# A change to a kernel

A Trainium2 kernel in raw Bass. Each change is traced through the code before it is run; then its result is given, and at the end why.

## The inputs

From the reference program:

~~~python
D_MODEL = 1024
BATCH = 1
SEQ = 256
DEPTH = 2
DEC_BATCH = 8
DEC_SEQ = 4
PAST_LEN = 2048
PAGE_SIZE = 128
CHUNK = 128
N_GROUPS_A = 8
D_A = 1024
GROUP_A = D_A // N_GROUPS_A
D_B = 1024
CONV_W = 3
D_PLE = 256
N_KEYS = 128
N_EXPERTS = N_KEYS * N_KEYS
PEER_HEADS = 8
D_QUERY = 256
D_HALF = D_QUERY // 2
TOPK = 16
PEER_BLOCK = 256
EPS = 1e-6
D_IN = 2 * D_A + 3 * D_B + 2 * D_MODEL
kernel_name = 'hybrid_gmlp_shortconv_peer_decoder_step'
_drawn_inputs = setup_inputs
def setup_inputs(seed: int = 0) -> dict:
    key = jax.random.key(seed)
    ks = jax.random.split(key, 32)
    f32 = jnp.float32
    nrm = lambda k, s, sc: (jax.random.normal(k, s, f32) * sc).astype(f32)
    gain = lambda k, s: 1.0 + 0.02 * jax.random.normal(k, s, f32)
    return {
        'x_prompt': nrm(ks[0], (BATCH, SEQ, D_MODEL), 1.0),
        'x_sample': nrm(ks[1], (DEC_BATCH, DEC_SEQ, D_MODEL), 1.0),
        'state_conv': nrm(ks[2], (DEPTH, DEC_BATCH, CONV_W - 1, D_B), 1.0),
        'p_prompt': nrm(ks[3], (DEPTH, BATCH, SEQ, D_PLE), 1.0),
        'p_sample': nrm(ks[4], (DEPTH, DEC_BATCH, DEC_SEQ, D_PLE), 1.0),
        'ln1': gain(ks[5], (DEPTH, D_MODEL)),
        'w_in': nrm(ks[6], (DEPTH, D_MODEL, D_IN), D_MODEL ** -0.5),
        'ln_v': gain(ks[7], (DEPTH, D_A)),
        'w_s': nrm(ks[8], (DEPTH, N_GROUPS_A, CHUNK, CHUNK), CHUNK ** -0.5),
        'b_s': gain(ks[9], (DEPTH, N_GROUPS_A, CHUNK)),
        'conv_w': nrm(ks[10], (DEPTH, CONV_W, D_B), CONV_W ** -0.5),
        'w_a': nrm(ks[11], (DEPTH, D_A, D_MODEL), D_A ** -0.5),
        'w_b': nrm(ks[12], (DEPTH, D_B, D_MODEL), D_B ** -0.5),
        'w_o': nrm(ks[13], (DEPTH, D_MODEL, D_MODEL), D_MODEL ** -0.5),
        'ln2': gain(ks[14], (DEPTH, D_MODEL)),
        'w_q': nrm(ks[15], (DEPTH, D_MODEL, PEER_HEADS * D_QUERY), D_MODEL ** -0.5),
        'k1': nrm(ks[16], (DEPTH, N_KEYS, D_HALF), D_HALF ** -0.5),
        'k2': nrm(ks[17], (DEPTH, N_KEYS, D_HALF), D_HALF ** -0.5),
        'u_tab': nrm(ks[18], (DEPTH, N_EXPERTS, D_MODEL), D_MODEL ** -0.5),
        'v_tab': nrm(ks[19], (DEPTH, N_EXPERTS, D_MODEL), PEER_HEADS ** -0.5),
        'ln3': gain(ks[20], (DEPTH, D_MODEL)),
        'w_pg': nrm(ks[21], (DEPTH, D_MODEL, D_MODEL), D_MODEL ** -0.5),
        'w_ple': nrm(ks[22], (DEPTH, D_PLE, D_MODEL), D_PLE ** -0.5),
        'ln_f': gain(ks[23], (D_MODEL,)),
    }
def setup_inputs(seed=0):
    import zlib
    import numpy as np
    out = dict(_drawn_inputs(seed))
    spreads = {}
    factors = {'ln3': 19.532, 'ln_f': 8.435}
    for name, (base, spread) in spreads.items():
        noise = np.random.default_rng([zlib.crc32(name.encode()), seed]).standard_normal(out[name].shape)
        drawn = base * np.exp(spread * noise) if base else spread * noise
        out[name] = __import__('jax').numpy.asarray(drawn.astype(out[name].dtype))
    for name, factor in factors.items():
        out[name] = (out[name] * factor).astype(out[name].dtype)
    return out
~~~

## The kernel

This version passes the check below. Parts that the changes do not touch are left out, as marked.

~~~python
import concourse.bass as bass
from concourse import mybir
from contextlib import ExitStack
P = 128
DEPTH = 2
D = 1024
C = D // P
SEQ, DEC_B, DEC_S = 256, 8, 4
DEC = DEC_B * DEC_S
T = SEQ + DEC
CHUNK = 128
GROUPS = 8
HEADS = 8
KEYS = 128
TOPK = 16
D_PLE = 256
CP = D_PLE // P
EPS = 1e-6
TT = 96
NT = T // TT
ROUTES = NT * HEADS
EXT = 2 + SEQ + DEC_B * (2 + DEC_S)
SEGS = ["v", "u", "c", "x", "b", "ga", "gb"]
Q_IN = 0
Q_A = 14
Q_B = 16
Q_O = 18
Q_Q = 20
Q_U = 24
Q_V = Q_U + KEYS // 4
Q_PG = Q_V + KEYS // 4
Q_PLE = Q_PG + 2
QUADS = Q_PLE + 1
UNITS = 4 * QUADS
U_TOP = 12
U_ONLY = 2
U_MIX = KEYS // 4 - U_TOP - U_ONLY
E_MIX = 4 * (U_TOP + U_ONLY)
EVACS = UNITS - KEYS
NORMS = 4
PREPS = 7
F32 = mybir.dt.float32
F32R = mybir.dt.float32r
U32 = mybir.dt.uint32
ALU = mybir.AluOpType
ACT = mybir.ActivationFunctionType
AX = mybir.AxisListType
LOWEST = -3.0e38
def hybrid_trunk(nc, stream, x_in, pe_in, conv_in, gains_in, ws_in, ws_blk_in, bias_in, keys_in,
                 y_out, conv_out, v_out):
    ctx = ExitStack()
    with ctx:
        def sb(name, shape, dt, where=ctx):
            return where.enter_context(nc.sbuf_tensor(name, shape, dt))
        def sem(name):
            return ctx.enter_context(nc.semaphore(name))
        raw = sb("raw", [P, 4, D], F32)
        w_hi = sb("w_hi", [P, 2, D], F32R)
        w_lo = sb("w_lo", [P, 2, D], F32R)
        h_hi = sb("h_hi", [P, C, T], F32R)
        h_lo = sb("h_lo", [P, C, T], F32R)
        gains = sb("gains", [P, DEPTH, 8, C], F32)
        iota = sb("iota", [P, P], F32)
        ident = sb("ident", [P, P], F32)
        ones = sb("ones", [P, P], F32)
        eps = sb("eps", [P, 1], F32)
        routeT = sb("routeT", [P, 3, T], F32)
        hot1 = sb("hot1", [P, 4, P], F32)
        hot2 = sb("hot2", [P, 4, P], F32)
        act_u = sb("act_u", [P, 2, T], F32)
# ... lines 71 to 84 left out
        after = sb("after", [P, C, 2 + 2 * DEC_B], F32, mixer)
        mixer.close()
        routing = ExitStack()
        scores = sb("scores", [TT, ROUTES, 2, KEYS], F32, routing)
        row = sb("row", [TT, 2, KEYS], F32, routing)
        top = sb("top", [TT, TOPK], F32, routing)
        cut = sb("cut", [TT, 2, KEYS], F32, routing)
        cand = sb("cand", [TT, TOPK, TOPK], F32, routing)
        cand2 = sb("cand2", [TT, TOPK, TOPK], F32, routing)
        hit = sb("hit", [TT, 2, TOPK, TOPK], F32, routing)
        best = sb("best", [TT, 2, TOPK], F32, routing)
        besti = sb("besti", [TT, 2, TOPK], U32, routing)
        bestf = sb("bestf", [TT, 2, TOPK], F32, routing)
        pick = sb("pick", [TT, TOPK], U32, routing)
        pick2 = sb("pick2", [TT, 2, TOPK], U32, routing)
        pickf = sb("pickf", [TT, 2, TOPK], F32, routing)
        route = sb("route", [TT, 3, ROUTES, TOPK], F32, routing)
        total = sb("total", [TT, ROUTES], F32, routing)
        keys = sb("keys", [P, 2, KEYS], F32, routing)
        routing.close()
        front.close()
        mat = sb("mat", [P, KEYS, T], F32)
        sq = ext[:, :, 0:T]
        ps = ctx.enter_context(nc.psum_tensor("ps", [P, 8, 512], F32))
        x_keep = nc.dram_tensor("x_keep", (P, C * T), F32, kind="Internal").ap()
        raw_in = [sem(f"raw_in{j}") for j in range(4)]
        hi = sem("hi")
        lo = sem("lo")
        mm = sem("mm")
        evac = sem("evac")
        passed = sem("passed")
# ... lines 116 to 125 left out
        back = sem("back")
# ... lines 127 to 134 left out
        mix_ok = sem("mix_ok")
# ... lines 136 to 140 left out
        s_used = sem("s_used")
# ... lines 142 to 146 left out
        ex_ok = sem("ex_ok")
        rt_w = sem("rt_w")
        rT_ok = sem("rT_ok")
        rT_in = sem("rT_in")
        one_ok = sem("one_ok")
        hot_ok = sem("hot_ok")
        g_ok = sem("g_ok")
        g_used = sem("g_used")
        au_used = sem("au_used")
        m_hi = sem("m_hi")
        m_lo = sem("m_lo")
        block = ctx.enter_context(nc.Block())
        def flat(ap):
            return ap.rearrange("p a b -> p (a b)")
        def sample(ap):
            return ap.rearrange("p c (b s) -> p c b s", b=DEC_B)
        def unit_ap(tensor, k):
            return tensor[:, bass.ds(k, 1), :].rearrange("p o n -> p (o n)")
        @block.sync
        def _(sp):
            quads = stream.rearrange("(q j) p n -> j q p n", j=4)
            for j in range(4):
                sp.dma_start(raw[:, j, :], quads[j, 0]).then_inc(raw_in[j], 16)
            with sp.Fori(1, DEPTH * QUADS) as q:
                free = [sp.snap(q * 4 + (j - 3)) for j in range(4)]
                for j in range(4):
                    src = quads[j][bass.ds(q, 1)].rearrange("o p n -> (o p) n")
                    sp.wait_ge(lo, free[j])
                    sp.dma_start(raw[:, j, :], src).then_inc(raw_in[j], 16)
        @block.gpsimd
        def _(pool):
            pool.dma_start(gains[:, :, :, :], gains_in).then_inc(gains_got, 16)
            pool.dma_start(x[:, :, :], x_in).then_inc(x_got, 16)
            pool.iota(iota[:, :], [[1, P]], base=0, channel_multiplier=0,
                      allow_small_or_imprecise_dtypes=True).then_inc(const_pool, 1)
            pool.wait_ge(const_dve, 3)
            pool.affine_select(ident[:, :], ident[:, :], [[-1, P]], ALU.is_equal, 0.0, base=0,
                               channel_multiplier=1).then_inc(const_pool, 1)
            with pool.Fori(0, DEPTH) as L:
# ... lines 186 to 189 left out
                pool.dma_start(ws[:, :, :], ws_in[bass.ds(L, 1)].rearrange("o p g t -> (o p) g t")
                               ).then_inc(mixw_got, 16)
                pool.dma_start(bias[:, :, :], bias_in[bass.ds(L, 1)]).then_inc(mixw_got, 16)
                pool.dma_start(prev[:, :, :, :].rearrange("p c b s -> p (c b s)"),
                               conv_in[bass.ds(L, 1)].rearrange("o p c b s -> (o p) (c b s)")
# ... lines 195 to 211 left out
                pool.sem_inc(passed, 1)
                pool.dma_start(conv_out[bass.ds(L, 1)].rearrange("o p c s -> (o p) (c s)"),
                               flat(after[:, :, :])).then_inc(out_c, 16)
                pool.wait_ge(s_used, L * GROUPS + GROUPS)
                pool.sem_inc(passed, 1)
                pool.dma_start(keys[:, :, :], keys_in[bass.ds(L, 1)].rearrange("o p h k -> (o p) h k")
                               ).then_inc(keys_got, 16)
                pool.wait_ge(x_new, L * 3 + 2)
                pool.sem_inc(passed, 1)
                pool.dma_start(x_keep, flat(x[:, :, :])).then_inc(kept, 16)
                pool.wait_ge(rT_in, L + 1)
                pool.sem_inc(passed, 1)
                pool.memset(mat[:, E_MIX:KEYS, :], 1.0).then_inc(one_ok, 1)
                pool.wait_ge(m_lo, L * KEYS + KEYS)
                pool.sem_inc(passed, 1)
                pool.dma_start(flat(x[:, :, :]), x_keep).then_inc(back, 16)
                pool.dma_start(z[:, 0:CP, :], pe_in[bass.ds(L, 1)].rearrange("o p c t -> (o p) c t")
                               ).then_inc(pe_got, 16)
# ... lines 230 to 236 left out
        def _(act):
            for _ in range(4):
                act.nop().then_inc(evac, 1)
            act.wait_ge(const_dve, 3)
            act.wait_ge(x_got, 16)
            with act.Fori(0, DEPTH) as L:
                q0 = act.snap(L * QUADS)
                u0 = act.snap(L * UNITS)
                def split(q, j):
                    act.wait_ge(raw_in[j], (q0 + q) * 16 + 16)
                    act.activation(w_hi[:, j % 2, :], raw[:, j, :], ACT.Copy).then_inc(hi, 1)
                def step(q, j, last=False):
                    act.wait_ge(mm, u0 + q * 4 + (j + 1))
                    if not last:
                        split(q + (j + 2) // 4, (j + 2) % 4)
                def segment(q_first, quads, evacuate):
                    with act.Fori(0, quads) as i:
                        for j in range(4):
                            step(i + q_first, j)
                            evacuate(i, j).then_inc(evac, 1)
                def squares(n, src):
                    act.activation(sq, src, ACT.Square).then_inc(sq_ok, 1)
                def mean_root(n):
                    act.wait_ge(ss_ok, L * NORMS + n)
                    act.activation(root[:, :], ps[:, 4, 0:T], ACT.Sqrt, bias=eps[:, 0:1],
                                   scale=1.0 / D).then_inc(rt_ok, 1)
                def upper(dst, src):
                    act.activation(dst, src, ACT.Copy).then_inc(op_hi, 1)
                def to_z(first, func):
                    def evacuate(i, j):
                        return act.activation(unit_ap(z, i * 4 + (first + j)), ps[:, j, 0:T], func)
                    return evacuate
# ... lines 269 to 296 left out
                segment(Q_B, 2, to_z(16, ACT.Copy))
                act.wait_ge(mix_ok, L + 1)
                upper(h_hi[:, :, :], t_op[:, :, :])
                segment(Q_O, 2, to_z(24, ACT.Copy))
# ... lines 301 to 307 left out
                for g in range(ROUTES // 2):
                    act.wait_ge(sc_ok, L * (ROUTES // 2) + (g + 1))
                    act.activation(scores[:, 2 * g:2 * g + 2, :, :].rearrange("p a b k -> p (a b k)"),
                                   ps[0:TT, 4 + g % 4, :], ACT.Copy).then_inc(sc_in, 1)
                def to_mat(i, j):
                    return act.activation(unit_ap(mat, i * 4 + j), ps[:, j, 0:T], ACT.Gelu_apprx_tanh)
                act.wait_ge(kept, L * 16 + 16)
                segment(Q_U, U_TOP, to_mat)
                act.wait_ge(top_ok, L + 1)
                act.activation(route[:, 2, :, :].rearrange("p r k -> p (r k)"),
                               route[:, 2, :, :].rearrange("p r k -> p (r k)"), ACT.Exp).then_inc(ex_ok, 1)
                def to_mat2(i, j):
                    return act.activation(unit_ap(mat, i * 4 + (4 * U_TOP + j)), ps[:, j, 0:T],
                                          ACT.Gelu_apprx_tanh)
                segment(Q_U + U_TOP, U_ONLY, to_mat2)
                with act.Fori(0, U_MIX) as i:
                    for j in range(4):
                        step(i + (Q_U + U_TOP + U_ONLY), j)
                        act.wait_ge(au_used, L * (4 * U_MIX) + i * 4 + (j + 1))
                        act.activation(act_u[:, j % 2, :], ps[:, j, 0:T], ACT.Gelu_apprx_tanh).then_inc(evac, 1)
                def mat_upper(e, j):
                    act.activation(h_hi[:, j, :], unit_ap(mat, e), ACT.Copy).then_inc(m_hi, 1)
                act.wait_ge(au_used, L * (4 * U_MIX) + (4 * U_MIX + 2))
                act.wait_ge(g_used, L * (T // 4) + (T // 4 + 2))
                mat_upper(0, 0)
                mat_upper(1, 1)
                with act.Fori(0, KEYS // 4 - 1) as i:
# ... lines 335 to 349 left out
                for j in range(4):
                    step(Q_PLE, j, last=(j >= 2))
                    for k in range(2):
                        a = act.activation(z[:, 16 + 2 * j + k, :], ps[:, (2 * j + k) % 4, 0:T], ACT.Copy)
                    a.then_inc(evac, 1)
            act.wait_ge(x_new, DEPTH * 3 + 1)
            act.activation(sq, x[:, :, :], ACT.Square).then_inc(sq_ok, 1)
            act.wait_ge(ss_ok, DEPTH * NORMS + 1)
            act.activation(root[:, :], ps[:, 4, 0:T], ACT.Sqrt, bias=eps[:, 0:1], scale=1.0 / D).then_inc(rt_ok, 1)
        @block.vector
        def _(dve):
            dve.memset(ones[:, :], 1.0).then_inc(const_dve, 1)
            dve.memset(ident[:, :], 1.0).then_inc(const_dve, 1)
            dve.memset(eps[:, :], EPS).then_inc(const_dve, 1)
            for _ in range(2):
# ... lines 365 to 370 left out
            def norm(gain_of, n, src):
                dve.wait_ge(rt_ok, n)
                dve.reciprocal(root[:, :], root[:, :])
                dve.drain()
                for c in range(C):
                    t = dve.scalar_tensor_tensor(out=t_op[:, c, :], in0=src[:, c, :], scalar=gain_of(c),
                                                 in1=root[:, :], op0=ALU.mult, op1=ALU.mult)
                t.then_inc(nt_ok, 1)
                dve.drain()
            with dve.Fori(0, DEPTH) as L:
                u0 = dve.snap(L * UNITS)
                def split(q, j):
                    dve.wait_ge(hi, u0 + q * 4 + (j + 1))
                    dve.tensor_tensor(w_lo[:, j % 2, :], raw[:, j, :], w_hi[:, j % 2, :].bitcast(F32),
                                      ALU.subtract).then_inc(lo, 1)
                def ahead(q, j):
                    split(q + (j + 2) // 4, (j + 2) % 4)
                def segment(q_first, quads):
                    dve.sem_inc(passed, 1)
                    with dve.Fori(0, quads) as i:
                        for j in range(4):
                            ahead(i + q_first, j)
                def gain(kind):
                    return lambda c: gains[:, bass.ds(L, 1), kind, c:c + 1].rearrange("p o c -> p (o c)")
                def evacuated(quads):
                    dve.wait_ge(evac, L * EVACS + (4 + 4 * quads))
                def lower(n, dst, src, upper_half):
                    dve.wait_ge(op_hi, L * PREPS + n)
                    dve.tensor_tensor(dst, src, upper_half.bitcast(F32), ALU.subtract).then_inc(op_lo, 1)
# ... lines 400 to 425 left out
                N = EXT - 2
# ... lines 427 to 438 left out
                dve.tensor_tensor(sample(z[:, 32:40, SEQ:T]), sample(z[:, 32:40, SEQ:T]),
                                  sample(tap[:, :, 2 + SEQ:EXT])[:, :, :, 0:DEC_S], ALU.mult).then_inc(ab_ok, 1)
                dve.drain()
                segment(11, 3)
# ... lines 443 to 451 left out
                dve.wait_ge(out_v, L * 16 + 16)
                dve.tensor_tensor(t_op[:, :, :], z[:, 0:8, :], z[:, 16:24, :], ALU.add).then_inc(mix_ok, 1)
                lower(4, h_lo[:, :, :], t_op[:, :, :], h_hi[:, :, :])
                segment(Q_O, 2)
                evacuated(Q_O + 2)
                dve.tensor_tensor(x[:, :, :], x[:, :, :], z[:, 24:32, :], ALU.add).then_inc(x_new, 1)
                dve.drain()
                norm(gain(2), L * NORMS + 3, x)
                lower(5, h_lo[:, :, :], t_op[:, :, :], h_hi[:, :, :])
                segment(Q_Q, 4)
                def top16(dst, idx, src, spare):
                    dve.max(dst[:, 0:8], src)
                    dve.drain()
                    dve.max_index(idx[:, 0:8], dst[:, 0:8], src)
                    dve.match_replace(spare, dst[:, 0:8], src, LOWEST)
                    dve.drain()
                    dve.max(dst[:, 8:16], spare)
                    dve.drain()
                    dve.max_index(idx[:, 8:16], dst[:, 8:16], spare)
                def choose(r):
                    dve.tensor_copy(row[:, :, :], scores[:, bass.ds(r, 1), :, :].rearrange("p o h k -> p (o h) k"))
                    dve.drain()
                    for half in range(2):
                        top16(best[:, half, :], besti[:, half, :], row[:, half, :], cut[:, half, :])
                    dve.drain()
                    dve.tensor_copy(bestf[:, :, :], besti[:, :, :])
                    dve.tensor_tensor(cand[:, :, :], best[:, 0, :].unsqueeze(2).to_broadcast([TT, TOPK, TOPK]),
                                      best[:, 1, :].unsqueeze(1).to_broadcast([TT, TOPK, TOPK]), ALU.add)
                    dve.drain()
                    top16(top[:, :], pick[:, :], flat(cand[:, :, :]), flat(cand2[:, :, :]))
                    dve.drain()
                    dve.tensor_scalar(pick2[:, 0, :], pick[:, :], 4, None, ALU.logical_shift_right)
                    dve.tensor_scalar(pick2[:, 1, :], pick[:, :], 15, None, ALU.bitwise_and)
                    dve.drain()
                    dve.tensor_copy(pickf[:, :, :], pick2[:, :, :])
                    dve.drain()
                    for half in range(2):
                        dve.tensor_tensor(hit[:, half, :, :],
                                          pickf[:, half, :].unsqueeze(2).to_broadcast([TT, TOPK, TOPK]),
                                          iota[0:TT, 0:TOPK].unsqueeze(1).to_broadcast([TT, TOPK, TOPK]), ALU.is_equal)
                    dve.drain()
                    for half in range(2):
                        dve.tensor_tensor(hit[:, half, :, :], hit[:, half, :, :],
                                          bestf[:, half, :].unsqueeze(1).to_broadcast([TT, TOPK, TOPK]), ALU.mult)
                    dve.drain()
                    dve.tensor_reduce(route[:, 0:2, bass.ds(r, 1), :].rearrange("p h o k -> p h (o k)"),
                                      hit[:, :, :, :], AX.X, ALU.add)
                    dve.tensor_scalar(route[:, 2, bass.ds(r, 1), :].rearrange("p o k -> p (o k)"), top[:, :],
                                      top[:, 0:1], None, ALU.subtract)
                dve.wait_ge(sc_in, L * (ROUTES // 2) + ROUTES // 2)
                dve.sem_inc(passed, 1)
                with dve.Fori(0, U_TOP) as i:
                    for j in range(4):
                        ahead(i + Q_U, j)
                        if j % 2 == 1:
                            choose(i * 2 + j // 2)
                dve.drain().then_inc(top_ok, 1)
                segment(Q_U + U_TOP, 1)
                dve.wait_ge(ex_ok, L + 1)
                dve.tensor_reduce(total[:, :], route[:, 2, :, :], AX.X, ALU.add)
                dve.drain()
                dve.reciprocal(total[:, :], total[:, :])
                dve.drain()
                dve.tensor_tensor(route[:, 2, :, :], route[:, 2, :, :],
                                  total[:, :].unsqueeze(2).to_broadcast([TT, ROUTES, TOPK]), ALU.mult)
                dve.drain().then_inc(rt_w, 1)
                segment(Q_U + U_TOP + 1, U_ONLY - 1)
                dve.wait_ge(rT_ok, L + 1)
                for k in range(3):
                    dve.tensor_copy(routeT[:, k, :], ps[:, 4 + k, 0:T])
                dve.drain().then_inc(rT_in, 1)
                def one_hots(g):
                    for k in range(4):
                        def col(a):
                            return routeT[:, a, bass.ds(g * 4 + k, 1)]
                        dve.tensor_scalar(hot1[:, k, :], iota[:, :], col(0), col(2), ALU.is_equal, ALU.mult)
                        dve.tensor_scalar(hot2[:, k, :], iota[:, :], col(1), None, ALU.is_equal)
                    dve.drain().then_inc(hot_ok, 1)
                dve.wait_ge(one_ok, L + 1)
                dve.sem_inc(passed, 1)
                with dve.Fori(0, U_MIX) as i:
                    for j in range(4):
                        g = i * 4 + j
                        one_hots(g)
                        ahead(i + (Q_U + U_TOP + U_ONLY), j)
                        dve.wait_ge(evac, L * EVACS + g + (4 * (Q_U + U_TOP + U_ONLY) + 5))
                        tile = unit_ap(mat, i * 4 + (E_MIX + j))
                        dve.tensor_tensor(tile, tile, act_u[:, j % 2, :], ALU.mult).then_inc(au_used, 1)
                        dve.drain()
                        dve.wait_ge(g_ok, L * (T // 4) + g + 1)
                        part = mat[:, :, bass.ds(g * 4, 4)]
                        dve.tensor_tensor(part, part, ps[:, 4 + j % 2, :].rearrange("p (k e) -> p e k", k=4),
                                          ALU.mult).then_inc(g_used, 1)
                        dve.drain()
                def mat_lower(e, j):
                    dve.wait_ge(m_hi, L * KEYS + e + 1)
                    dve.tensor_tensor(h_lo[:, j, :], unit_ap(mat, e), h_hi[:, j, :].bitcast(F32),
                                      ALU.subtract).then_inc(m_lo, 1)
                mat_lower(0, 0)
                mat_lower(1, 1)
                with dve.Fori(0, KEYS // 4 - 1) as i:
                    for j in range(4):
                        ahead(i + Q_V, j)
                        mat_lower(i * 4 + (j + 2), (j + 2) % 4)
                for j in range(4):
                    ahead(Q_PG - 1, j)
                    if j < 2:
                        mat_lower(KEYS - 2 + j, j + 2)
                dve.wait_ge(mm, u0 + 4 * Q_PG)
                dve.wait_ge(back, L * 16 + 16)
                for c in range(C):
# ... lines 563 to 572 left out
                dve.drain()
                dve.tensor_tensor(x[:, :, :], x[:, :, :], z[:, 16:24, :], ALU.add).then_inc(x_new, 1)
                dve.drain()
            norm(lambda c: gains[:, 0, 7, c:c + 1], DEPTH * NORMS + 1, x)
        @block.tensor
        def _(pe):
            pe.wait_ge(const_dve, 3)
            pe.wait_ge(const_pool, 2)
            def sum_squares(n):
                pe.wait_ge(sq_ok, n)
                for c in range(C):
                    m = pe.matmul(ps[:, 4, 0:T], ones[:, :], sq[:, c, :], start=(c == 0), stop=(c == C - 1))
                m.then_inc(ss_ok, 1)
            with pe.Fori(0, DEPTH) as L:
                u0 = pe.snap(L * UNITS)
                e0 = pe.snap(L * EVACS)
                def product(out, w, j, col, rhs_hi, rhs_lo, first, last):
                    wh = w_hi[:, j % 2, col:col + P]
                    wl = w_lo[:, j % 2, col:col + P]
                    pe.matmul(out, wh, rhs_hi, start=first, stop=False)
                    pe.matmul(out, wh, rhs_lo, start=False, stop=False)
                    return pe.matmul(out, wl, rhs_hi, start=False, stop=last)
                def unit(q, j, evac_q, a_hi, a_lo):
                    pe.wait_ge(lo, u0 + q * 4 + (j + 1))
                    pe.wait_ge(evac, e0 + evac_q * 4 + (j + 1))
                    for c in range(C):
                        m = product(ps[:, j, 0:T], None, j, c * P, a_hi[:, c, :], a_lo[:, c, :], c == 0, c == C - 1)
                    m.then_inc(mm, 1)
                def segment(q_first, quads, a_hi=h_hi, a_lo=h_lo, skipped=0):
                    pe.sem_inc(passed, 1)
                    with pe.Fori(0, quads) as i:
                        for j in range(4):
                            unit(i + q_first, j, i + (q_first - skipped), a_hi, a_lo)
                def operand(n):
                    pe.wait_ge(op_lo, L * PREPS + n)
# ... lines 608 to 624 left out
                for g in range(GROUPS):
                    if g >= 4:
                        pe.wait_ge(s_used, L * GROUPS + (g - 3))
                    out = ps[:, 4 + g % 4, 0:T]
                    pe.matmul(out, ones[0:1, :], bias[0:1, g, :], start=True, stop=False)
# ... lines 630 to 632 left out
                    pe.matmul(out[:, SEQ:T], v_tok[0:DEC, 2, g * P:g * P + P], ws_blk[:, g, :],
                              start=False, stop=True).then_inc(s_ok, 1)
                segment(8, 6)
                operand(2)
# ... lines 637 to 644 left out
                pe.wait_ge(keys_got, L * 16 + 16)
                pe.wait_ge(evac, e0 + (4 + 4 * (Q_Q + 4)))
                for r in range(ROUTES):
                    g, tile, head = r // 2, r // HEADS, r % HEADS
                    if r % 2 == 0 and g >= 4:
                        pe.wait_ge(sc_in, L * (ROUTES // 2) + (g - 3))
                    for half in range(2):
                        at = r % 2 * 2 * KEYS + half * KEYS
# ... lines 653 to 659 left out
                for k in range(3):
                    for tile in range(NT):
                        m = pe.transpose(ps[:, 4 + k, tile * TT:tile * TT + TT],
                                         route[:, k, tile * HEADS:tile * HEADS + HEADS, :].rearrange(
                                             "p r k -> p (r k)"), ident[0:TT, 0:TT])
                m.then_inc(rT_ok, 1)
                with pe.Fori(0, U_MIX) as i:
                    for j in range(4):
                        q = i + (Q_U + U_TOP + U_ONLY)
                        unit(q, j, q, h_hi, h_lo)
                        pe.wait_ge(hot_ok, L * (T // 4) + i * 4 + (j + 1))
                        pe.wait_ge(g_used, L * (T // 4) + i * 4 + (j + 1))
                        for k in range(4):
                            m = pe.matmul(ps[:, 4 + j % 2, k * P:k * P + P], hot2[:, k, :], hot1[:, k, :],
                                          start=True, stop=True)
                        m.then_inc(g_ok, 1)
                def expert_unit(q, j, e, first=False, last=False):
                    pe.wait_ge(lo, u0 + q * 4 + (j + 1))
                    pe.wait_ge(m_lo, L * KEYS + e + 1)
                    for c in range(C):
                        m = product(ps[:, c, 0:T], None, j, c * P, h_hi[:, j, :], h_lo[:, j, :], first, last)
                    m.then_inc(mm, 1)
                for j in range(4):
                    expert_unit(Q_V, j, j, first=(j == 0))
# ... lines 684 to 692 left out
                for j in range(4):
                    pe.wait_ge(lo, u0 + (4 * Q_PLE + j + 1))
                    pe.wait_ge(evac, e0 + (4 * (Q_PLE - KEYS // 4) + j + 3))
                    for k in range(2):
                        for c in range(CP):
                            m = product(ps[:, (2 * j + k) % 4, 0:T], None, j, (k * CP + c) * P,
                                        b_hi[:, c, :], b_lo[:, c, :], c == 0, c == CP - 1)
                    m.then_inc(mm, 1)
            sum_squares(DEPTH * NORMS + 1)
def kernel(x_prompt, x_sample, state_conv, p_prompt, p_sample, ln1, w_in, ln_v, w_s, b_s, conv_w, w_a, w_b,
# ... lines 703 to 706 left out
    def lay(a):
        return np.ascontiguousarray(np.asarray(a))
    def tiles(w):
        w = np.asarray(w)
        k, n = w.shape
        return w.reshape(k // P, P, n // P, P).transpose(2, 1, 0, 3).reshape(n // P, P, k)
# ... lines 713 to 732 left out
    def tokens(prompt, sample):
        f = prompt.shape[-1]
        a = np.concatenate([np.asarray(prompt).reshape(SEQ, f), np.asarray(sample).reshape(DEC, f)])
        return lay(a.T.reshape(f // P, P, T).transpose(1, 0, 2))
    def per_feature(a):
        return np.asarray(a).reshape(C, P).T
# ... lines 739 to 745 left out
    keys = np.stack([np.asarray(k1).transpose(0, 2, 1), np.asarray(k2).transpose(0, 2, 1)], axis=2)
# ... lines 747 to 759 left out
    ins = [nc.dram_tensor(n, a.shape, F32, kind="ExternalInput").ap() for n, a in arrays.items()]
    shapes = {"y_out": (P, C, T), "conv_out": (DEPTH, P, C, 2 + 2 * DEC_B),
              "v_out": (DEPTH, P, C, DEC)}
    outs = [nc.dram_tensor(n, sh, F32, kind="ExternalOutput").ap() for n, sh in shapes.items()]
    hybrid_trunk(nc, *ins, *outs)
    got = run_bass_kernel_spmd(nc, [arrays], core_ids=[0]).results[0]
    y = got["y_out"].transpose(2, 1, 0).reshape(T, D)
    after = got["conv_out"]
# ... lines 768 to 772 left out
~~~

## The check

Each version is built for the chip and then run in the instruction-level simulator with its race detector on. The run must end, and the outputs must be finite and agree with the reference within bounds. A version can fail by a data race, a semaphore race, a deadlock, NaN or inf, wrong values, a read of memory that it has not written, or a refusal by the build. The simulator fills memory that was never written with NaN and refuses most reads of bytes that still belong to an earlier tile.

## Change 1, to the kernel above

~~~diff
--- before.py
+++ after.py
@@ -32,9 +32,12 @@
 Q_PLE = Q_PG + 2
 QUADS = Q_PLE + 1
 UNITS = 4 * QUADS
-U_TOP = 12
-U_ONLY = 2
-U_MIX = KEYS // 4 - U_TOP - U_ONLY
+U_MIX = 12
+GROUP = 4
+N_GROUPS = T // GROUP
+PER_QUAD = N_GROUPS // U_MIX
+U_ONLY = 3
+U_TOP = KEYS // 4 - U_ONLY - U_MIX
 E_MIX = 4 * (U_TOP + U_ONLY)
 EVACS = UNITS - KEYS
 NORMS = 4
@@ -86,25 +89,25 @@
         mixer.close()
         routing = ExitStack()
         scores = sb("scores", [TT, ROUTES, 2, KEYS], F32, routing)
-        row = sb("row", [TT, 2, KEYS], F32, routing)
-        top = sb("top", [TT, TOPK], F32, routing)
-        cut = sb("cut", [TT, 2, KEYS], F32, routing)
-        cand = sb("cand", [TT, TOPK, TOPK], F32, routing)
-        cand2 = sb("cand2", [TT, TOPK, TOPK], F32, routing)
-        hit = sb("hit", [TT, 2, TOPK, TOPK], F32, routing)
-        best = sb("best", [TT, 2, TOPK], F32, routing)
-        besti = sb("besti", [TT, 2, TOPK], U32, routing)
-        bestf = sb("bestf", [TT, 2, TOPK], F32, routing)
-        pick = sb("pick", [TT, TOPK], U32, routing)
-        pick2 = sb("pick2", [TT, 2, TOPK], U32, routing)
-        pickf = sb("pickf", [TT, 2, TOPK], F32, routing)
-        route = sb("route", [TT, 3, ROUTES, TOPK], F32, routing)
+        row = sb("row", [TT, 4, KEYS], F32, routing)
+        best = sb("best", [TT, 4, TOPK], F32, routing)
+        besti = sb("besti", [TT, 4, TOPK], U32, routing)
+        bestf = sb("bestf", [TT, 4, TOPK], F32, routing)
+        hit = sb("hit", [TT, 4, TOPK, TOPK], F32, routing)
+        top = sb("top", [TT, 2, TOPK], F32, routing)
+        pick = sb("pick", [TT, 2, TOPK], U32, routing)
+        pick2 = sb("pick2", [TT, 4, TOPK], U32, routing)
+        pickf = sb("pickf", [TT, 4, TOPK], F32, routing)
+        route = sb("route", [TT, ROUTES, 3, TOPK], F32, routing)
         total = sb("total", [TT, ROUTES], F32, routing)
-        keys = sb("keys", [P, 2, KEYS], F32, routing)
         routing.close()
         front.close()
         mat = sb("mat", [P, KEYS, T], F32)
         sq = ext[:, :, 0:T]
+        keys = z[:, 5 * C, 0:2 * KEYS].rearrange("p (h k) -> p h k", h=2)
+        cut = hit[:, 0:2, :, :].rearrange("p r (h a) b -> p (r h) (a b)", h=2)
+        cand = hit[:, 2:4, :, :]
+        cand2 = row[:, :, :].rearrange("p (r h) (a b) -> p r (h a) b", r=2, b=TOPK)
         ps = ctx.enter_context(nc.psum_tensor("ps", [P, 8, 512], F32))
         x_keep = nc.dram_tensor("x_keep", (P, C * T), F32, kind="Internal").ap()
         raw_in = [sem(f"raw_in{j}") for j in range(4)]
@@ -148,7 +151,6 @@
         rt_w = sem("rt_w")
         rT_ok = sem("rT_ok")
         rT_in = sem("rT_in")
-        one_ok = sem("one_ok")
         hot_ok = sem("hot_ok")
         g_ok = sem("g_ok")
         g_used = sem("g_used")
@@ -212,16 +214,20 @@
                 pool.sem_inc(passed, 1)
                 pool.dma_start(conv_out[bass.ds(L, 1)].rearrange("o p c s -> (o p) (c s)"),
                                flat(after[:, :, :])).then_inc(out_c, 16)
-                pool.wait_ge(s_used, L * GROUPS + GROUPS)
+                pool.wait_ge(mix_ok, L + 1)
                 pool.sem_inc(passed, 1)
                 pool.dma_start(keys[:, :, :], keys_in[bass.ds(L, 1)].rearrange("o p h k -> (o p) h k")
                                ).then_inc(keys_got, 16)
                 pool.wait_ge(x_new, L * 3 + 2)
                 pool.sem_inc(passed, 1)
                 pool.dma_start(x_keep, flat(x[:, :, :])).then_inc(kept, 16)
-                pool.wait_ge(rT_in, L + 1)
-                pool.sem_inc(passed, 1)
-                pool.memset(mat[:, E_MIX:KEYS, :], 1.0).then_inc(one_ok, 1)
+                with pool.Fori(Q_U, Q_V) as q:
+                    for j in range(4):
+                        n = q * 4 + (j + 2)
+                        pool.wait_ge(hi, L * UNITS + n + 1)
+                        pool.sem_inc(passed, 1)
+                        pool.tensor_tensor(w_lo[:, j % 2, :], raw[:, (j + 2) % 4, :],
+                                           w_hi[:, j % 2, :].bitcast(F32), ALU.subtract).then_inc(lo, 1)
                 pool.wait_ge(m_lo, L * KEYS + KEYS)
                 pool.sem_inc(passed, 1)
                 pool.dma_start(flat(x[:, :, :]), x_keep).then_inc(back, 16)
@@ -314,8 +320,7 @@
                 act.wait_ge(kept, L * 16 + 16)
                 segment(Q_U, U_TOP, to_mat)
                 act.wait_ge(top_ok, L + 1)
-                act.activation(route[:, 2, :, :].rearrange("p r k -> p (r k)"),
-                               route[:, 2, :, :].rearrange("p r k -> p (r k)"), ACT.Exp).then_inc(ex_ok, 1)
+                act.activation(route[:, :, 2, :], route[:, :, 2, :], ACT.Exp).then_inc(ex_ok, 1)
                 def to_mat2(i, j):
                     return act.activation(unit_ap(mat, i * 4 + (4 * U_TOP + j)), ps[:, j, 0:T],
                                           ACT.Gelu_apprx_tanh)
@@ -328,7 +333,7 @@
                 def mat_upper(e, j):
                     act.activation(h_hi[:, j, :], unit_ap(mat, e), ACT.Copy).then_inc(m_hi, 1)
                 act.wait_ge(au_used, L * (4 * U_MIX) + (4 * U_MIX + 2))
-                act.wait_ge(g_used, L * (T // 4) + (T // 4 + 2))
+                act.wait_ge(g_used, L * N_GROUPS + (N_GROUPS + 2))
                 mat_upper(0, 0)
                 mat_upper(1, 1)
                 with act.Fori(0, KEYS // 4 - 1) as i:
@@ -459,90 +464,106 @@
                 norm(gain(2), L * NORMS + 3, x)
                 lower(5, h_lo[:, :, :], t_op[:, :, :], h_hi[:, :, :])
                 segment(Q_Q, 4)
-                def top16(dst, idx, src, spare):
-                    dve.max(dst[:, 0:8], src)
-                    dve.drain()
-                    dve.max_index(idx[:, 0:8], dst[:, 0:8], src)
-                    dve.match_replace(spare, dst[:, 0:8], src, LOWEST)
-                    dve.drain()
-                    dve.max(dst[:, 8:16], spare)
-                    dve.drain()
-                    dve.max_index(idx[:, 8:16], dst[:, 8:16], spare)
-                def choose(r):
-                    dve.tensor_copy(row[:, :, :], scores[:, bass.ds(r, 1), :, :].rearrange("p o h k -> p (o h) k"))
-                    dve.drain()
-                    for half in range(2):
-                        top16(best[:, half, :], besti[:, half, :], row[:, half, :], cut[:, half, :])
-                    dve.drain()
+                def top16(pairs):
+                    for dst, idx, src, spare in pairs:
+                        dve.max(dst[:, 0:8], src)
+                    dve.drain()
+                    for dst, idx, src, spare in pairs:
+                        dve.match_replace(spare, dst[:, 0:8], src, LOWEST)
+                        dve.max_index(idx[:, 0:8], dst[:, 0:8], src)
+                    dve.drain()
+                    for dst, idx, src, spare in pairs:
+                        dve.max(dst[:, 8:16], spare)
+                    dve.drain()
+                    for dst, idx, src, spare in pairs:
+                        dve.max_index(idx[:, 8:16], dst[:, 8:16], spare)
+                    dve.drain()
+                def choose(pair):
+                    grid = [TT, 2, TOPK, TOPK]
+                    dve.tensor_copy(row[:, :, :].rearrange("p h k -> p (h k)"),
+                                    scores[:, bass.ds(pair * 2, 2), :, :].rearrange("p r h k -> p (r h k)"))
+                    dve.drain()
+                    top16([(best[:, h, :], besti[:, h, :], row[:, h, :], cut[:, h, :]) for h in range(4)])
                     dve.tensor_copy(bestf[:, :, :], besti[:, :, :])
-                    dve.tensor_tensor(cand[:, :, :], best[:, 0, :].unsqueeze(2).to_broadcast([TT, TOPK, TOPK]),
-                                      best[:, 1, :].unsqueeze(1).to_broadcast([TT, TOPK, TOPK]), ALU.add)
-                    dve.drain()
-                    top16(top[:, :], pick[:, :], flat(cand[:, :, :]), flat(cand2[:, :, :]))
-                    dve.drain()
-                    dve.tensor_scalar(pick2[:, 0, :], pick[:, :], 4, None, ALU.logical_shift_right)
-                    dve.tensor_scalar(pick2[:, 1, :], pick[:, :], 15, None, ALU.bitwise_and)
+                    by_route = best[:, :, :].rearrange("p (r h) k -> p r h k", h=2)
+                    dve.tensor_tensor(cand[:, :, :, :], by_route[:, :, 0, :].unsqueeze(3).to_broadcast(grid),
+                                      by_route[:, :, 1, :].unsqueeze(2).to_broadcast(grid), ALU.add)
+                    dve.drain()
+                    top16([(top[:, r, :], pick[:, r, :], flat(cand[:, r, :, :]), flat(cand2[:, r, :, :]))
+                           for r in range(2)])
+                    ranks = pick2[:, :, :].rearrange("p (r h) k -> p r h k", h=2)
+                    dve.tensor_scalar(ranks[:, :, 0, :], pick[:, :, :], 4, None, ALU.logical_shift_right)
+                    dve.tensor_scalar(ranks[:, :, 1, :], pick[:, :, :], 15, None, ALU.bitwise_and)
                     dve.drain()
                     dve.tensor_copy(pickf[:, :, :], pick2[:, :, :])
-                    dve.drain()
-                    for half in range(2):
-                        dve.tensor_tensor(hit[:, half, :, :],
-                                          pickf[:, half, :].unsqueeze(2).to_broadcast([TT, TOPK, TOPK]),
-                                          iota[0:TT, 0:TOPK].unsqueeze(1).to_broadcast([TT, TOPK, TOPK]), ALU.is_equal)
-                    dve.drain()
-                    for half in range(2):
-                        dve.tensor_tensor(hit[:, half, :, :], hit[:, half, :, :],
-                                          bestf[:, half, :].unsqueeze(1).to_broadcast([TT, TOPK, TOPK]), ALU.mult)
-                    dve.drain()
-                    dve.tensor_reduce(route[:, 0:2, bass.ds(r, 1), :].rearrange("p h o k -> p h (o k)"),
-                                      hit[:, :, :, :], AX.X, ALU.add)
-                    dve.tensor_scalar(route[:, 2, bass.ds(r, 1), :].rearrange("p o k -> p (o k)"), top[:, :],
-                                      top[:, 0:1], None, ALU.subtract)
+                    for r in range(2):
+                        dve.tensor_scalar(route[:, bass.ds(pair * 2 + r, 1), 2, :].rearrange("p o k -> p (o k)"),
+                                          top[:, r, :], top[:, r, 0:1], None, ALU.subtract)
+                    dve.drain()
+                    grid = [TT, 4, TOPK, TOPK]
+                    dve.tensor_tensor(hit[:, :, :, :], pickf[:, :, :].unsqueeze(3).to_broadcast(grid),
+                                      iota[0:TT, 0:TOPK].unsqueeze(1).unsqueeze(1).to_broadcast(grid),
+                                      ALU.is_equal)
+                    dve.drain()
+                    dve.tensor_tensor(hit[:, :, :, :], hit[:, :, :, :],
+                                      bestf[:, :, :].unsqueeze(2).to_broadcast(grid), ALU.mult)
+                    dve.drain()
+                    for r in range(2):
+                        dve.tensor_reduce(route[:, bass.ds(pair * 2 + r, 1), 0:2, :].rearrange(
+                            "p o h k -> p (o h) k"), hit[:, 2 * r:2 * r + 2, :, :], AX.X, ALU.add)
                 dve.wait_ge(sc_in, L * (ROUTES // 2) + ROUTES // 2)
                 dve.sem_inc(passed, 1)
-                with dve.Fori(0, U_TOP) as i:
-                    for j in range(4):
-                        ahead(i + Q_U, j)
-                        if j % 2 == 1:
-                            choose(i * 2 + j // 2)
+                with dve.Fori(0, ROUTES // 2) as pair:
+                    choose(pair)
                 dve.drain().then_inc(top_ok, 1)
-                segment(Q_U + U_TOP, 1)
+                before = KEYS - -(-4 * (3 * TOPK + 1) * ROUTES // (4 * T)) - 1
+                dve.memset(mat[:, E_MIX:before, :], 1.0)
                 dve.wait_ge(ex_ok, L + 1)
-                dve.tensor_reduce(total[:, :], route[:, 2, :, :], AX.X, ALU.add)
+                dve.tensor_reduce(total[:, :], route[:, :, 2, :], AX.X, ALU.add)
                 dve.drain()
                 dve.reciprocal(total[:, :], total[:, :])
                 dve.drain()
-                dve.tensor_tensor(route[:, 2, :, :], route[:, 2, :, :],
+                dve.tensor_tensor(route[:, :, 2, :], route[:, :, 2, :],
                                   total[:, :].unsqueeze(2).to_broadcast([TT, ROUTES, TOPK]), ALU.mult)
                 dve.drain().then_inc(rt_w, 1)
-                segment(Q_U + U_TOP + 1, U_ONLY - 1)
                 dve.wait_ge(rT_ok, L + 1)
                 for k in range(3):
                     dve.tensor_copy(routeT[:, k, :], ps[:, 4 + k, 0:T])
                 dve.drain().then_inc(rT_in, 1)
                 def one_hots(g):
-                    for k in range(4):
-                        def col(a):
-                            return routeT[:, a, bass.ds(g * 4 + k, 1)]
-                        dve.tensor_scalar(hot1[:, k, :], iota[:, :], col(0), col(2), ALU.is_equal, ALU.mult)
-                        dve.tensor_scalar(hot2[:, k, :], iota[:, :], col(1), None, ALU.is_equal)
-                    dve.drain().then_inc(hot_ok, 1)
-                dve.wait_ge(one_ok, L + 1)
-                dve.sem_inc(passed, 1)
-                with dve.Fori(0, U_MIX) as i:
-                    for j in range(4):
-                        g = i * 4 + j
-                        one_hots(g)
-                        ahead(i + (Q_U + U_TOP + U_ONLY), j)
-                        dve.wait_ge(evac, L * EVACS + g + (4 * (Q_U + U_TOP + U_ONLY) + 5))
-                        tile = unit_ap(mat, i * 4 + (E_MIX + j))
-                        dve.tensor_tensor(tile, tile, act_u[:, j % 2, :], ALU.mult).then_inc(au_used, 1)
-                        dve.drain()
-                        dve.wait_ge(g_ok, L * (T // 4) + g + 1)
-                        part = mat[:, :, bass.ds(g * 4, 4)]
-                        dve.tensor_tensor(part, part, ps[:, 4 + j % 2, :].rearrange("p (k e) -> p e k", k=4),
+                    for k in range(GROUP):
+                        dve.tensor_scalar(hot1[:, k, :], iota[:, :], routeT[:, 0, bass.ds(g * GROUP + k, 1)],
+                                          routeT[:, 2, bass.ds(g * GROUP + k, 1)], ALU.is_equal, ALU.mult)
+                    grid = [P, GROUP, P]
+                    dve.tensor_tensor(hot2[:, :, :], iota[:, :].unsqueeze(1).to_broadcast(grid),
+                                      routeT[:, 1, bass.ds(g * GROUP, GROUP)].unsqueeze(2).to_broadcast(grid),
+                                      ALU.is_equal).then_inc(hot_ok, 1)
+                def spread(i, last=False):
+                    tile_after = {1: 0, 3: 1, 4: 2, 5: 3}
+                    tiles = 0
+                    for k in range(PER_QUAD):
+                        g = i * PER_QUAD + k
+                        dve.wait_ge(g_ok, L * N_GROUPS + g + 1)
+                        if not (last and k == PER_QUAD - 1):
+                            one_hots(g + 1)
+                        dve.wait_ge(au_used, L * (4 * U_MIX) + i * 4 + (tiles + 2))
+                        part = mat[:, :, bass.ds(g * GROUP, GROUP)]
+                        dve.tensor_tensor(part, part, ps[:, 4 + k % 2, :].rearrange("p (k e) -> p e k", k=GROUP),
                                           ALU.mult).then_inc(g_used, 1)
-                        dve.drain()
+                        if k in tile_after:
+                            j = tile_after[k]
+                            dve.wait_ge(evac, L * EVACS + i * 4 + (4 * (Q_U + U_TOP + U_ONLY) + 5 + j))
+                            dve.wait_ge(g_used, L * N_GROUPS + g + 3)
+                            tile = unit_ap(mat, i * 4 + (E_MIX + j))
+                            dve.tensor_tensor(tile, tile, act_u[:, j % 2, :], ALU.mult).then_inc(au_used, 1)
+                            tiles += 1
+                dve.memset(mat[:, before:KEYS, :], 1.0)
+                one_hots(0)
+                dve.drain()
+                with dve.Fori(0, U_MIX - 1) as i:
+                    spread(i)
+                spread(U_MIX - 1, last=True)
+                dve.drain()
                 def mat_lower(e, j):
                     dve.wait_ge(m_hi, L * KEYS + e + 1)
                     dve.tensor_tensor(h_lo[:, j, :], unit_ap(mat, e), h_hi[:, j, :].bitcast(F32),
@@ -586,7 +607,7 @@
             with pe.Fori(0, DEPTH) as L:
                 u0 = pe.snap(L * UNITS)
                 e0 = pe.snap(L * EVACS)
-                def product(out, w, j, col, rhs_hi, rhs_lo, first, last):
+                def product(out, j, col, rhs_hi, rhs_lo, first, last):
                     wh = w_hi[:, j % 2, col:col + P]
                     wl = w_lo[:, j % 2, col:col + P]
                     pe.matmul(out, wh, rhs_hi, start=first, stop=False)
@@ -596,7 +617,7 @@
                     pe.wait_ge(lo, u0 + q * 4 + (j + 1))
                     pe.wait_ge(evac, e0 + evac_q * 4 + (j + 1))
                     for c in range(C):
-                        m = product(ps[:, j, 0:T], None, j, c * P, a_hi[:, c, :], a_lo[:, c, :], c == 0, c == C - 1)
+                        m = product(ps[:, j, 0:T], j, c * P, a_hi[:, c, :], a_lo[:, c, :], c == 0, c == C - 1)
                     m.then_inc(mm, 1)
                 def segment(q_first, quads, a_hi=h_hi, a_lo=h_lo, skipped=0):
                     pe.sem_inc(passed, 1)
@@ -660,24 +681,33 @@
                 for k in range(3):
                     for tile in range(NT):
                         m = pe.transpose(ps[:, 4 + k, tile * TT:tile * TT + TT],
-                                         route[:, k, tile * HEADS:tile * HEADS + HEADS, :].rearrange(
-                                             "p r k -> p (r k)"), ident[0:TT, 0:TT])
+                                         route[:, tile * HEADS:tile * HEADS + HEADS, k, :],
+                                         ident[0:TT, 0:TT])
                 m.then_inc(rT_ok, 1)
                 with pe.Fori(0, U_MIX) as i:
+                    groups_at = [5, 10, 16, 21, 26, 31]
+                    done, k = 0, 0
                     for j in range(4):
-                        q = i + (Q_U + U_TOP + U_ONLY)
-                        unit(q, j, q, h_hi, h_lo)
-                        pe.wait_ge(hot_ok, L * (T // 4) + i * 4 + (j + 1))
-                        pe.wait_ge(g_used, L * (T // 4) + i * 4 + (j + 1))
-                        for k in range(4):
-                            m = pe.matmul(ps[:, 4 + j % 2, k * P:k * P + P], hot2[:, k, :], hot1[:, k, :],
-                                          start=True, stop=True)
-                        m.then_inc(g_ok, 1)
+                        pe.wait_ge(lo, u0 + i * 4 + (4 * (Q_U + U_TOP + U_ONLY) + j + 1))
+                        pe.wait_ge(evac, e0 + i * 4 + (4 * (Q_U + U_TOP + U_ONLY) + j + 1))
+                        for c in range(C):
+                            m = product(ps[:, j, 0:T], j, c * P, h_hi[:, c, :], h_lo[:, c, :], c == 0, c == C - 1)
+                            if c == C - 1:
+                                m.then_inc(mm, 1)
+                            done += 1
+                            if done in groups_at:
+                                pe.wait_ge(hot_ok, L * N_GROUPS + i * PER_QUAD + (k + 1))
+                                pe.wait_ge(g_used, L * N_GROUPS + i * PER_QUAD + (k + 1))
+                                for t in range(GROUP):
+                                    m = pe.matmul(ps[:, 4 + k % 2, t * P:t * P + P], hot2[:, t, :], hot1[:, t, :],
+                                                  start=True, stop=True)
+                                m.then_inc(g_ok, 1)
+                                k += 1
                 def expert_unit(q, j, e, first=False, last=False):
                     pe.wait_ge(lo, u0 + q * 4 + (j + 1))
                     pe.wait_ge(m_lo, L * KEYS + e + 1)
                     for c in range(C):
-                        m = product(ps[:, c, 0:T], None, j, c * P, h_hi[:, j, :], h_lo[:, j, :], first, last)
+                        m = product(ps[:, c, 0:T], j, c * P, h_hi[:, j, :], h_lo[:, j, :], first, last)
                     m.then_inc(mm, 1)
                 for j in range(4):
                     expert_unit(Q_V, j, j, first=(j == 0))
@@ -695,7 +725,7 @@
                     pe.wait_ge(evac, e0 + (4 * (Q_PLE - KEYS // 4) + j + 3))
                     for k in range(2):
                         for c in range(CP):
-                            m = product(ps[:, (2 * j + k) % 4, 0:T], None, j, (k * CP + c) * P,
+                            m = product(ps[:, (2 * j + k) % 4, 0:T], j, (k * CP + c) * P,
                                         b_hi[:, c, :], b_lo[:, c, :], c == 0, c == CP - 1)
                     m.then_inc(mm, 1)
             sum_squares(DEPTH * NORMS + 1)
~~~

### Trace

1. The diff, hunk by hunk.
   - Constants: `U_MIX = 12`, `U_ONLY = 3`, `U_TOP = 32 - 3 - 12 = 17`, `N_GROUPS = 72`, `PER_QUAD = 6`, `E_MIX = 80`.
   - Buffers: routing tensors are widened to route pairs. `route` becomes `[TT, 24, 3, 16]`, `keys` moves into `z[:, 40]`, and `cut`, `cand`, `cand2` become views of `hit` and `row`.
   - Semaphores: `one_ok` goes.
   - Pool: `keys` load waits for `mix_ok`; the memset of `mat` goes; a loop splits weights into `w_lo` and increments `lo`.
   - Scalar engine: `Exp` on `route[:, :, 2, :]`; `g_used` bound uses `N_GROUPS`.
   - Vector engine: `top16`, `choose` by pairs, two memsets of `mat`, `one_hots`, `spread`; no `ahead` in the U quads.
   - Tensor engine: `product` loses an argument, transposes read the new `route`, hot matmuls sit between products at `groups_at`.

2. Do the counts fit? `12 * 6 = 72` groups and `12 * 4 = 48` tiles cover units 80..127. `groups_at` has six entries up to 31, below 32 products. `ROUTES = 24` gives 12 pairs. The counts agree.

3. Do the aliases in `choose` hold? `cut` is `hit[0:2]`, `cand` is `hit[2:4]`. `cand2` is `row`, written by `match_replace` after the first `top16` ends with a drain, when `row` has been read for the last time. `hit` is rewritten after the second `top16` and another drain. The `route` column 2 reads `top` after a drain. Closed.

4. Does the first memset touch `route`? `before`: `-4*49*24 = -4704`, floor-divided by 1152 gives -5, so `128 - 5 - 1 = 122`. Units 80..121 are set to 1.0 while `route` and `total` (4704 bytes) live. That is safe if they lie in the last six units of `mat` (6912 bytes); the allocations that fix the offset are left out, as is the use of `z[:, 40]`. No verdict rests on them.

5. Hot buffers and PSUM: group g's matmuls wait for `hot_ok >= g+1`; `one_hots(g + 1)` waits for `g_ok >= g+1`, so the previous reads are done. If the two omitted increments are starting credits of two on `g_used`, bank `4 + k%2` is reused only after the read of g-2. In `spread`, the tile waits for `g_used >= g+3`, its own product's increment, and the next part waits for `au_used` of the tiles already made. These replace the removed drains. The Trainium skill says a drain does not make a same-engine read-after-write safe while a semaphore does; these are semaphores. Closed.

6. Removed waits before the group products: the old loop did `dve.wait_ge(evac, ... + 5)` ahead of each `part`. Now group 0 of quad 0 runs after `g_ok >= 1` and an `au_used` wait, with no `evac` wait ahead of it. Let n0 = 4*(Q_U+20). `part = mat[:, :, ...]` reads and writes every unit, 0..79 among them, which the scalar engine writes. Is unit 79 ordered? The tensor engine's j = 0 waits for `evac >= n0 + 1`; with four starting increments this says only that unit index n0-4, e = 76, is evacuated. `lo >= n0 + 1` follows `hi` n0+1, given in the step for e = 78 before its `evacuate`; that orders e = 77. `groups_at` fires at product 5, inside that same j = 0, so nothing adds e = 78 or 79. `rT_ok` tells that the matmuls are done, not the evacuation. The `evac` wait in `spread` comes at k = 1, one part too late. So `to_mat2` writes of units 78 and 79 and the first `part` have no printed order. In time the vector engine usually comes later, after copies, a memset and `one_hots`, but no line enforces it. This is a data race unless an unseen wait covers it.

7. Who increments `lo` now? The vector engine through `split`, and Pool: `...ALU.subtract).then_inc(lo, 1)`. Handoff into the U quads, layer 0, Q_U = 24, so the first U unit is index 96. The last vector split there is `ahead(23, 3)`, index 97, raising the count to 98; it waits for `hi >= 98`. Pool's first is q = 24, j = 0, n = 98, and it waits for `hi >= 99`.

8. Does `hi >= 99` imply that the vector engine finished index 97? The scalar engine gives it in `step(24, 0)`, after `mm >= 97`. That follows unit 96, which waited for `lo >= 97`: index 96 is split, index 97 is not implied. Other printed chains: `kept` follows `x_new`, raised before `segment(Q_Q, 4)`; the scores wait on `evac`, raised by the scalar engine; sync's load of index 98 needs only `lo >= 95`. None passes through the vector split of index 97.

9. What does that permit? The tensor engine waits for `lo >= 98` before unit 97. If the vector split of 97 is late and Pool's of 98 lands first, the count is 97 + 1 = 98 and the wait is met by Pool's increment. Unit 97 would then read `w_lo[1]` before it is written. Before the change one in-order queue made every increment, so the value named the split. Here two different increments can meet one wait.

10. The handoff back: Pool's last n is 4*Q_V + 1, while the vector engine's `ahead(Q_V, 0)` is 4*Q_V + 2, gated by `hi >= 4*Q_V + 3`, which follows unit 4*Q_V and so `lo >= 4*Q_V + 1`. Pool's last increment is again unordered with it. The same fault occurs at the exit and in both layers. Within Pool's own run, consecutive splits take their numbers from one queue, and each waits for `hi`, given after the `mm` of the unit two before it; that middle stretch closes.

11. Liveness: the scalar engine waits for `top_ok`, which comes from `choose` alone and no longer depends on splits; Pool's loop depends only on `hi`; `rt_w` follows `ex_ok`. The tensor engine's first mix unit waits for `hot_ok` after `rT_ok` has been given. No cycle is found.

12. Weighing: two ordering faults stand. The shared `lo` is met first, at the start of layer 0's U quads, and does not depend on a particular engine being slow for an order checker. The unevacuated units 78 and 79 come later in the same layer. The forecast is a refusal by the race detector over `lo`, with the `mat` data race as the runner-up.

Verdict before the run: it fails with a semaphore race (chance of passing: 14 in 100).

### Result

The version was refused by the build.

~~~text
AssertionError: matmul: the stationary operand (lhsT) lowers to [[1152, 96], [48, 8], [1, 16]], which must be a [K, M] pattern with exactly one free dimension (got 3 dims including the partition dim); slice or rearrange lhsT so its free dims merge (the compiler back end: "RHS AP can only have one free dimension")
  line 794, in kernel: hybrid_trunk(nc, *ins, *outs)
  line 598, in hybrid_trunk: @block.tensor
  line 683, in _: m = pe.transpose(ps[:, 4 + k, tile * TT:tile * TT + TT],
~~~

## Trying a fix

The message refuses the stationary operand of `pe.transpose`. `[1152, 96]` is the partition dimension: 24 * 3 * 16 = 1152 elements per row over `TT` = 96 partitions. `[48, 8]` is `HEADS` routes, 3 * 16 apart, and `[1, 16]` is `TOPK`. Because 48 is not 16, the two free dimensions cannot merge. The declaration `route = sb("route", [TT, ROUTES, 3, TOPK], F32, routing)` set this off; the old order put eight routes side by side as one run of 128. A repair must give free dimensions that merge into one, as that run does. A rearrange at the transpose alone cannot close the gaps, and a copy would need space and ordering. So `[TT, 3, ROUTES, TOPK]` returns, with every printed use indexed to match. The stationary operands of `product` and the hot matmuls already have one free dimension.

~~~diff
--- before.py
+++ after.py
@@ -99,5 +99,5 @@
         pick2 = sb("pick2", [TT, 4, TOPK], U32, routing)
         pickf = sb("pickf", [TT, 4, TOPK], F32, routing)
-        route = sb("route", [TT, ROUTES, 3, TOPK], F32, routing)
+        route = sb("route", [TT, 3, ROUTES, TOPK], F32, routing)
         total = sb("total", [TT, ROUTES], F32, routing)
         routing.close()
@@ -321,5 +321,5 @@
                 segment(Q_U, U_TOP, to_mat)
                 act.wait_ge(top_ok, L + 1)
-                act.activation(route[:, :, 2, :], route[:, :, 2, :], ACT.Exp).then_inc(ex_ok, 1)
+                act.activation(route[:, 2, :, :], route[:, 2, :, :], ACT.Exp).then_inc(ex_ok, 1)
                 def to_mat2(i, j):
                     return act.activation(unit_ap(mat, i * 4 + (4 * U_TOP + j)), ps[:, j, 0:T],
@@ -498,5 +498,5 @@
                     dve.tensor_copy(pickf[:, :, :], pick2[:, :, :])
                     for r in range(2):
-                        dve.tensor_scalar(route[:, bass.ds(pair * 2 + r, 1), 2, :].rearrange("p o k -> p (o k)"),
+                        dve.tensor_scalar(route[:, 2, bass.ds(pair * 2 + r, 1), :].rearrange("p o k -> p (o k)"),
                                           top[:, r, :], top[:, r, 0:1], None, ALU.subtract)
                     dve.drain()
@@ -510,6 +510,6 @@
                     dve.drain()
                     for r in range(2):
-                        dve.tensor_reduce(route[:, bass.ds(pair * 2 + r, 1), 0:2, :].rearrange(
-                            "p o h k -> p (o h) k"), hit[:, 2 * r:2 * r + 2, :, :], AX.X, ALU.add)
+                        dve.tensor_reduce(route[:, 0:2, bass.ds(pair * 2 + r, 1), :].rearrange(
+                            "p h o k -> p h (o k)"), hit[:, 2 * r:2 * r + 2, :, :], AX.X, ALU.add)
                 dve.wait_ge(sc_in, L * (ROUTES // 2) + ROUTES // 2)
                 dve.sem_inc(passed, 1)
@@ -520,9 +520,9 @@
                 dve.memset(mat[:, E_MIX:before, :], 1.0)
                 dve.wait_ge(ex_ok, L + 1)
-                dve.tensor_reduce(total[:, :], route[:, :, 2, :], AX.X, ALU.add)
+                dve.tensor_reduce(total[:, :], route[:, 2, :, :], AX.X, ALU.add)
                 dve.drain()
                 dve.reciprocal(total[:, :], total[:, :])
                 dve.drain()
-                dve.tensor_tensor(route[:, :, 2, :], route[:, :, 2, :],
+                dve.tensor_tensor(route[:, 2, :, :], route[:, 2, :, :],
                                   total[:, :].unsqueeze(2).to_broadcast([TT, ROUTES, TOPK]), ALU.mult)
                 dve.drain().then_inc(rt_w, 1)
@@ -682,6 +682,6 @@
                     for tile in range(NT):
                         m = pe.transpose(ps[:, 4 + k, tile * TT:tile * TT + TT],
-                                         route[:, tile * HEADS:tile * HEADS + HEADS, k, :],
-                                         ident[0:TT, 0:TT])
+                                         route[:, k, tile * HEADS:tile * HEADS + HEADS, :].rearrange(
+                                             "p r k -> p (r k)"), ident[0:TT, 0:TT])
                 m.then_inc(rT_ok, 1)
                 with pe.Fori(0, U_MIX) as i:
~~~

Eight routes of 16 choices now lie side by side, so each transpose reads one run of 128 and the refusal goes. The size of `route` stays 4608 bytes, so no address and no count moves. The build had hidden the rest: Pool's first `lo` increment is still unordered with the vector engine's last one, and the first `part` can meet late writes of units 78 and 79. The semaphore race is the likely next message, so a pass is improbable. Chance of passing: 9 in 100.

The patched version failed with a semaphore race.

~~~text
SemaphoreRace: Pool (I-196) increments semaphore 105:lo from 98 to 99 and is not ordered after SP (I-6028)'s wait for it >= 98, which can be met by DVE (I-2690) (incremented it to 98) and also by this update: on hardware the wait may pass after either.
~~~

### A second try, on top of the first

The run shows that the first fault is gone and that another one, which it hid, now shows. It is the handoff of steps 7 to 9, met by another waiter. SP waits for `lo >= 98` before it refills `raw[:, 1, :]`: 25 * 4 + 1 - 3 = 98. DVE's split of index 97 should give that count. Pool's first split has n = 4 * 24 + 2 = 98 and waits only for `hi >= 99`, which implies index 96 and not 97, so its increment may arrive first. Pool's `.then_inc(lo, 1)` set this off. The repair tried here chains all increments of `lo` at both handoffs: Pool waits for n of them, and DVE for 4 * `Q_V` + 2 before it resumes (step 10). The missing wait of step 6, over units 78 and 79, is supplied too.

~~~diff
--- before.py
+++ after.py
@@ -225,4 +225,5 @@
                     for j in range(4):
                         n = q * 4 + (j + 2)
+                        pool.wait_ge(lo, L * UNITS + n)
                         pool.wait_ge(hi, L * UNITS + n + 1)
                         pool.sem_inc(passed, 1)
@@ -558,4 +559,5 @@
                             dve.tensor_tensor(tile, tile, act_u[:, j % 2, :], ALU.mult).then_inc(au_used, 1)
                             tiles += 1
+                evacuated(Q_U + U_TOP + U_ONLY)
                 dve.memset(mat[:, before:KEYS, :], 1.0)
                 one_hots(0)
@@ -571,4 +573,6 @@
                 mat_lower(0, 0)
                 mat_lower(1, 1)
+                dve.wait_ge(lo, u0 + (4 * Q_V + 2))
+                dve.sem_inc(passed, 1)
                 with dve.Fori(0, KEYS // 4 - 1) as i:
                     for j in range(4):
~~~

Every increment of `lo` now follows the one before it, so any increment that a wait did not count comes after those it counted. The new waits close no cycle: Pool's last split needs only `hi`, raised before `mat_upper`, and units 78 and 79 are evacuated without the hot matmuls. Three risks remain: the left-out allocations under the early memset of `mat`, reuse of `z[:, 40]`, and the same-engine ordering that replaced drains. A pass is somewhat likelier than not. Chance of passing: 62 in 100.

The patched version passed the check.

The last run confirms that the refusal and the race on `lo` are gone; it ran in the simulator, not on a chip. No run tested the exit wait or the `evac` wait alone. The patch cures the race but over-orders: one wait before Pool's loop would do, and queueing Pool's next split behind a pending one is given up. "needs only `hi`" is false: that split now waits for `lo` too.

## Why change 1 failed

The rule that decides the refusal comes from the message: a stationary operand must have exactly one free dimension. Before the change the routes of one column lay side by side, so the two free dimensions of the slice merged into one run of 128.

The first run showed a second fault. For a wait for at least a count, an increment that it did not count is safe when ordered after the wait, or after the increments that it counted. Pool's was ordered after neither. Before the change one in-order vector queue made every increment of `lo`.

On a chip. The build refuses this version, so no program exists and nothing reaches a chip.

The trace in hindsight. Step 1 noted "transposes read the new `route`", and no later step tested that operand. Step 3 looked at `route` only for when column 2 is written. The form of the access pattern was assumed legal, although the hunk itself drops the `.rearrange` that had merged it.

Step 5 also misapplies the skill: the DRAIN that does not make a same-engine read-after-write safe is the automatic flush after each vector operation, not an explicit `dve.drain()`, on which step 3 itself rests. This has no part in either fault.

Step 12 ranked two ordering faults first, but a refusal by the build comes before any run. Once the refusal was mended, the first run bore out steps 7 to 9, with another waiter: SP's wait before a refill of `raw`, where step 9 named the tensor engine. Step 8 had looked at SP only for the load of index 98.

Step 6 also miscounts: the `evac` wait in `spread` stands behind the `part` of k = 1, so two parts go ahead of it, not one. Its suspicion is unchanged by that.

Steps 6 and 10 were reported by no run. The patched version adds a wait at each place and passes, which fits both suspicions without proving that the checker would have reported them.

To carry over. When a change reorders the dimensions of a buffer that feeds `pe.transpose` or a stationary operand, write out the lowered steps and counts of that slice and check that its free dimensions merge into one, before any tracing of semaphores. When a second engine takes over a semaphore, order its first increment after the last one of the first engine, or after every wait that the last one serves, and check every waiter, SP included. Do the same where the first engine takes the semaphore back.
